# A change to a kernel

A Trainium2 kernel in Tile. Each change is traced through the code before it is run; then its result is given, and at the end why.

## The inputs

From the reference program:

~~~python
D_MODEL = 1024
BATCH = 1
SEQ = 512
DEPTH = 2
MEM_LEN = 256
HEAD_DIM = 64
DIFF_HEADS = 4
DIFF_QK = 32
DIFF_V = 2 * DIFF_QK
MLA_HEADS = 4
MLA_Q_RANK = 256
MLA_KV_RANK = 128
MLA_NOPE = 64
MLA_ROPE = 32
MLA_V = 64
SWA_Q_HEADS = 8
SWA_KV_HEADS = 2
SWA_GROUP = SWA_Q_HEADS // SWA_KV_HEADS
SWA_WINDOW = 128
D_MIX = DIFF_HEADS * DIFF_V + MLA_HEADS * MLA_V + SWA_Q_HEADS * HEAD_DIM
IN_SIZES = [DIFF_HEADS * 2 * DIFF_QK, DIFF_HEADS * 2 * DIFF_QK, DIFF_HEADS * DIFF_V,
            MLA_Q_RANK, MLA_KV_RANK, MLA_ROPE,
            SWA_Q_HEADS * HEAD_DIM, SWA_KV_HEADS * HEAD_DIM, SWA_KV_HEADS * HEAD_DIM]
D_IN = sum(IN_SIZES)
IN_SPLITS = [int(v) for v in np.cumsum(IN_SIZES)[:-1]]
X_HEADS = 4
X_HEAD_DIM = D_MODEL // X_HEADS
D_FF = -(-8 * D_MODEL // (3 * 256)) * 256
N_ALIBI = DIFF_HEADS + SWA_Q_HEADS
QBLK = 128
ROPE_THETA = 10000.0
EPS = 1e-6
N_MEM = 256
MIX_HALF = D_MODEL // 2
A_HEADS = 4
A_HEAD_DIM = MIX_HALF // A_HEADS
PAD_MULTIPLE = 2048
def setup_inputs(seed=0):
    out = dict(first_inputs(seed))
    for name, value in second_inputs(seed + 1).items():
        if name != "x":
            out[name + "_2"] = value
    return out
def setup_inputs(seed=0):
    import zlib
    import numpy as np
    out = dict(_drawn_inputs(seed))
    spreads = {}
    factors = {'diff_head_g': 2.928,
     'mla_q_norm_g': 8.0,
     'mla_kv_norm_g': 8.0,
     'g_x_pre': 3.226,
     'g_x_post': 2.923,
     'g_ffn_pre': 2.871,
     'g_ffn_post': 3.966,
     'mem_norm_g_2': 8.0,
     'mix_norm_g_2': 4.55,
     'xattn_norm_g_2': 8.0,
     'mlp_norm_g_2': 4.621,
     'ev_q_norm_g_2': 8.0,
     'ev_k_norm_g_2': 8.0,
     'ev_conv_b_2': 3.495,
     'ev_gate_a_b_2': 8.0,
     'ev_gate_x_b_2': 8.0,
     'od_scale_2': 4.84,
     'xa_q_norm_g_2': 8.0,
     'xa_k_norm_g_2': 8.0}
    for name, (base, spread) in spreads.items():
        noise = np.random.default_rng([zlib.crc32(name.encode()), seed]).standard_normal(out[name].shape)
        drawn = base * np.exp(spread * noise) if base else spread * noise
        out[name] = __import__('jax').numpy.asarray(drawn.astype(out[name].dtype))
    for name, factor in factors.items():
        out[name] = (out[name] * factor).astype(out[name].dtype)
    return out
~~~

## The kernel

This version passes the check below. Parts that the changes do not touch are left out, as marked.

~~~python
import math
from contextlib import ExitStack
import numpy as np
import concourse.bass as bass
import concourse.tile as tile
from concourse import mybir
from concourse._compat import with_exitstack
F32 = mybir.dt.float32
F32R = mybir.dt.float32r
I32 = mybir.dt.int32
AF = mybir.ActivationFunctionType
ALU = mybir.AluOpType
AX = mybir.AxisListType
P = 128
S = 512
NT = S // P
D = 1024
KD = D // P
MEM = 256
# ... lines 20 to 37 left out
for _ in range(4):
# ... lines 39 to 43 left out
    cols = {}
# ... lines 45 to 48 left out
    sl = np.zeros((P, 6))
# ... lines 50 to 79 left out
def two_blocks(ctx: ExitStack, tc: tile.TileContext, I, out):
# ... lines 81 to 95 stand in the diff
        cnt[0] += 1
# ... lines 97 to 114 stand in the diff
    nsm = _SMALL.shape[1]
# ... lines 116 to 120 left out
    ident = cs("ident")
# ... lines 122 to 127 left out
    def load_x(src, after=None):
# ... lines 129 to 133 left out
    def load_bcast(row, after=None):
        t = r4([P, D], F32, "gb")
        hold(t, after)
# ... lines 137 to 143 stand in the diff
        v = sm(n, "var")
        if add is None:
            nc.gpsimd.tensor_scalar(v, ssq, inv, EPS, op0=ALU.mult, op1=ALU.add)
        else:
            nc.vector.scalar_tensor_tensor(
                out=v, in0=ssq, scalar=inv, in1=add, op0=ALU.mult, op1=ALU.add)
        r = sm(n, "rstd")
        nc.gpsimd.tensor_tensor(out=r, in0=v, in1=nhalf[:, :n], op=ALU.pow)
        return r
# ... lines 153 to 171 stand in the diff
            (eng or nc.vector).tensor_tensor(out=l, in0=src, in1=h.bitcast(F32), op=ALU.subtract)
        else:
            nc.scalar.activation(h, src, AF.Copy, scale=gain)
            nc.vector.scalar_tensor_tensor(
                out=l, in0=src, scalar=gain, in1=h.bitcast(F32), op0=ALU.mult, op1=ALU.subtract)
    def sq_halves(src, h, ssq):
        for hf in range(2):
# ... lines 179 to 188 left out
    def norm_halves(src, gb, out_half, tag, ssq=None, h=None):
        if h is None:
            h = [r2([P, S], F32, "h") for _ in range(2)]
        if ssq is None:
            ssq = sm(2, "ssq")
            sq_halves(src, h, ssq)
        r = rstd2(ssq, 1.0 / D)
        for j in range(2):
            a, b = j * 512, j * 512 + 512
            nc.vector.scalar_tensor_tensor(
                out=h[j], in0=src[:, a:b], scalar=r, in1=gb[:, a:b], op0=ALU.mult, op1=ALU.mult)
            pt = ps(tag, "tr")
# ... lines 201 to 211 stand in the diff
            prenorm_tile(x[t], gb, act, t, tag)
        return act
    def load_chunk(pieces, nk=2, ncols=512):
        raw = rawp.tile([P, nk, ncols], F32, tag="raw", name=nm("raw"))
        for (p0, p1), (c0, c1), ap in pieces:
            nc.sync.dma_start(out=raw[p0:p1, :, c0:c1], in_=ap)
        H = wp.tile([P, nk, ncols], F32R, tag="w", name=nm("wH"))
        L = wp.tile([P, nk, ncols], F32R, tag="w", name=nm("wL"))
# ... lines 220 to 222 left out
    def cols_of(w, ranges, row0=0, nk=2):
        n = sum(b - a for a, b in ranges)
        def src(kc):
            pieces, c = [], 0
            for a, b in ranges:
                r0 = row0 + kc * nk * P
                ap = w[r0:r0 + nk * P, a:b].rearrange("(k p) n -> p k n", p=P)
                pieces.append(((0, P), (c, c + b - a), ap))
                c += b - a
            return load_chunk(pieces, nk, n)
        src.nk = nk
        return src, n
    def three(o, wh, wl, ah, al, first, last, a_mode):
        if a_mode:
            mm(o, wh, ah, first, False)
            mm(o, wh, al, False, False)
            mm(o, wl, ah, False, last)
        else:
# ... lines 241 to 247 stand in the diff
        nk = getattr(src, "nk", 2)
        nkc = act.nk // nk
        banks = banks_of(tag, len(groups), "pA")
        ch = {}
        for a, b in ([(0, T // 2), (T // 2, T)] if halves else [(0, T)]):
            for kc in range(nkc):
                if kc not in ch:
                    ch[kc] = src(kc)
                H, L = ch[kc]
                for g, (c0, c1) in enumerate(groups):
                    for k2 in range(nk):
                        k = kc * nk + k2
                        three(banks[g][:, a:b], H[:, k2, c0:c1], L[:, k2, c0:c1],
# ... lines 261 to 267 stand in the diff
        nk = getattr(src, "nk", 2)
        nkc = act.nk // nk
        korder = korder or list(range(nkc))
        banks = banks_of(tag, nt, "pB")
        ch = {}
        def go(t, i):
            if i not in ch:
                ch[i] = src(korder[i])
            H, L = ch[i]
            for k2 in range(nk):
                k = korder[i] * nk + k2
                three(banks[t][:, :b - a], H[:, k2, a:b], L[:, k2, a:b],
                      act.h(k, t * P, (t + 1) * P), act.l(k, t * P, (t + 1) * P),
                      i == 0 and k2 == 0, i == nkc - 1 and k2 == nk - 1, False)
        if t_outer:
            for t in range(nt):
                for i in range(nkc):
                    go(t, i)
                evac(t, banks[t])
        else:
            for i in range(nkc):
                for t in range(nt):
                    go(t, i)
            for t in range(nt):
                evac(t, banks[t])
    def slab_AB(srcn, act, a_groups, evac_a, b_cols, evac_b):
# ... lines 294 to 304 stand in the diff
        q = [sm(2, "ssq2") for _ in range(NT)]
# ... lines 306 to 312 stand in the diff
                    nc.scalar.activation(junk, yt, AF.Square, accum_out=q[t][:, hf:hf + 1])
                    eng = nc.gpsimd if hf == 0 else nc.vector
                    eng.tensor_tensor(out=yt, in0=yt, in1=gb[:, a:b], op=ALU.mult)
                else:
                    nc.scalar.activation(junk, bank, AF.Square, accum_out=q[t][:, hf:hf + 1])
                    nc.vector.tensor_tensor(out=yt, in0=bank, in1=gb[:, a:b], op=ALU.mult)
                if hf == 1:
                    r = rstd2(q[t], 1.0 / D)
                    ssq = sm(2, "ssqx")
                    h = [r2([P, S], F32, "h") for _ in range(2)] if nxt is not None else None
# ... lines 323 to 337 stand in the diff
            a, b = hf * 512, hf * 512 + 512
            def f(t, bank):
                xs = x[t][:, a:b]
                nc.vector.tensor_tensor(out=xs, in0=bank, in1=xs, op=ALU.add)
                if nxt is not None:
                    junk = r2([P, S], F32, "sqj")
                    nc.scalar.activation(junk, xs, AF.Square, accum_out=q[t][:, hf:hf + 1])
# ... lines 345 to 353 stand in the diff
    def distances():
        pos = I["positions"]
        pp = sm(NT, "pos_p", I32)
# ... lines 357 to 381 left out
        pp = sm(NT, "pos_p", I32)
# ... lines 383 to 412 left out
    def mem_norm(memrow, grow, after=None):
        gb = load_bcast(grow, after)
        act = Act(8, MEM, "mem")
        for t in range(MEM // P):
# ... lines 417 to 433 stand in the diff
            slab_A(cols_of(wkv, [(h * 256, h * 256 + 256)], nk=4), act, ev, tag)
# ... lines 435 to 451 stand in the diff
                        nc.tensor.transpose(pt[:, i * 256 + t * P:i * 256 + (t + 1) * P],
                                            kn[t][:, gg * P:(gg + 1) * P], ident)
# ... lines 454 to 457 left out
    def head_norm(bank, dst, nh, hd):
        ssq = sm(nh, "hssq")
# ... lines 460 to 462 left out
        r = rstd_of(ssq, nh, 1.0 / hd)
        for h in range(nh):
            nc.vector.tensor_scalar(dst[:, h * hd:(h + 1) * hd], bank[:, h * hd:(h + 1) * hd],
# ... lines 466 to 494 stand in the diff
        cos, sin = tabs
# ... lines 496 to 506 left out
        nc.vector.tensor_reduce(out=lsum, in_=lpr.rearrange("p (a b) -> p a b", a=2),
# ... lines 508 to 521 stand in the diff
        nc.vector.tensor_scalar(hg, hg, 1.0 - lam_init, None, op0=ALU.mult)
# ... lines 523 to 528 left out
        def ev_cq(g, bank):
            H, L = r2([P, S], F32R, "cqH"), r2([P, S], F32R, "cqL")
            put_hl(H, L, bank, gain=qsc[:, 2 + g:3 + g])
            for r in range(2):
                h = 2 * g + r
                move(sq[h // 4][0:64, h % 4, :], H[64 * r:64 * r + 64, :])
                move(sq[h // 4][64:128, h % 4, :], L[64 * r:64 * r + 64, :])
# ... lines 536 to 542 stand in the diff
            r = rstd_of(ssq, 1, 1.0 / n)
            nc.vector.tensor_scalar(lat, bank[:, c0:c0 + n], r, None, op0=ALU.mult)
            tp = ps(tag, "ltr")
            for k in range(n // P):
                nc.tensor.transpose(tp[:, k * P:(k + 1) * P], lat[:, k * P:(k + 1) * P], ident)
            for k in range(n // P):
                h, l = dst(k)
                put_hl(h[:, t * P:(t + 1) * P], l[:, t * P:(t + 1) * P], tp[:, k * P:(k + 1) * P],
                       gain=gains[:, k:k + 1])
# ... lines 552 to 577 left out
        vt = [r4([P, 2, 384], F32, "vt") for _ in range(2)]
        ckH, ckL = r2([P, S], F32R, "ckvH"), r2([P, S], F32R, "ckvL")
        def ev_s1(t, bank):
            nc.scalar.copy(vt[t // 2][:, t % 2, :], bank[:, 0:384])
            latent(bank, 384, 128, lambda k: (ckH, ckL), gkv, t)
        slab_B(cols_of(w, [(512, 768), (1824, 1952), (1024, 1152)]), act, ev_s1)
        def va(kt, h):
            return vt[kt // 2][:, kt % 2, h * 64:(h + 1) * 64]
        def vc(kt, g):
            return vt[kt // 2][:, kt % 2, 256 + g * 64:256 + (g + 1) * 64]
        stacks = []
        def slab_diff(j):
            dq, dk = a8([P, 4, S], F32R, "dq"), a8([P, 4, S], F32R, "dk")
            def ev(g, bank):
                H, L = r2([P, S], F32R, "dH"), r2([P, S], F32R, "dL")
# ... lines 593 to 600 left out
        mix = Act(8, S, "mix")
        ndt = distances()
        slope8 = cs("swaslope")
        def swa_tile(t):
            k0, k1 = max(0, (t - 1) * P), min(S, (t + 2) * P)
            n = k1 - k0
            nkt = n // P
            m0 = k0 - (t - 1) * P
# ... lines 609 to 626 stand in the diff
                nc.vector.tensor_tensor(out=nmm, in0=nmx, in1=nsink[:, 4 * g:4 * g + 4], op=ALU.min)
                dd = sm(4, "dd")
                nc.gpsimd.tensor_tensor(out=dd, in0=nmm, in1=sink[:, 4 * g:4 * g + 4], op=ALU.add)
                es = sm(4, "es")
# ... lines 631 to 656 stand in the diff
        swa_tile(0)
        swa_tile(1)
        slab_diff(1)
# ... lines 660 to 675 stand in the diff
                        nc.vector.tensor_tensor_reduce(
                            out=pm[m], in0=sc, in1=ndt[t], scale=-DIFF_SLOPES[h], scalar=BIG,
# ... lines 678 to 682 left out
                    nc.vector.scalar_tensor_tensor(out=cc, in0=cc, scalar=ss[:, 0:1], in1=nlam,
                                                   op0=ALU.mult, op1=ALU.mult)
# ... lines 685 to 703 stand in the diff
            nc.scalar.activation(sqr, tb, AF.Square)
            ssq = sm(8, "dssq")
            nc.vector.tensor_reduce(out=ssq, in_=sqr.rearrange("p (a b) -> p a b", b=64),
# ... lines 707 to 710 left out
            rr = rstd_of(ssq, 8, 1.0 / 64, add=e0)
            on = r2([P, S], F32, "don")
# ... lines 713 to 719 stand in the diff
        diff_pair(0)
# ... lines 721 to 727 left out
        for t in range(NT):
            ts_ = slice(t * P, (t + 1) * P)
            qp = ps("mm", "mqp")
# ... lines 731 to 737 left out
            kp = ps("mm", "mkp")
# ... lines 739 to 741 left out
            nc.scalar.copy(ks[:, :, 0:64], kp3[:, :, 0:64])
            nc.gpsimd.tensor_copy(ks[:, :, 64:96],
# ... lines 744 to 750 stand in the diff
                put_hl(dst[0][:96, :, ts_], dst[1][:96, :, ts_], t3[:96], gain=scl)
# ... lines 752 to 789 stand in the diff
        wo = I["w_out"][l]
        def src_out(a):
            def src(kc):
# ... lines 793 to 797 left out
                return load_chunk([
                    ((64 * g, 64 * g + 64), (0, 512),
# ... lines 800 to 806 stand in the diff
        qT = {}
        for hf in range(2):
            qt = [r4([P, 2, S], F32, "xq") for _ in range(2)]
            def ev(g, bank, hf=hf, qt=qt):
# ... lines 811 to 814 left out
        act3, nx = next_norm(I["g_ffn_pre"][l])
# ... lines 816 to 820 left out
        accs = None
        res = None
        for ci, (s0, s1) in enumerate(chunks):
            f = Act(2 * (s1 - s0), S, "f")
            for s in range(s0, s1):
                def ev(g, bank, s=s, st={}):
# ... lines 827 to 832 left out
                    nc.scalar.activation(sg, st[j], AF.Silu)
# ... lines 834 to 840 stand in the diff
                if first:
# ... lines 842 to 853 stand in the diff
                    nx(t, ssq, h)
                    if spill is not None:
# ... lines 856 to 858 left out
    def even_layer(act):
        w = I["ev_w_in_2"][0]
# ... lines 861 to 873 stand in the diff
                    scalar=BIG, op0=ALU.add, op1=ALU.min, accum_out=nmx)
                ss = sm(1, "ess")
                nc.scalar.activation(p[:, :n], p[:, :n], AF.Exp, scale=-1.0, bias=nmx, accum_out=ss)
# ... lines 877 to 883 stand in the diff
                if t % 2 == 0:
# ... lines 885 to 900 stand in the diff
        nl, al = sm(4, "nl"), sm(4, "al")
# ... lines 902 to 912 left out
        nc.vector.tensor_tensor(out=lu, in0=lu, in1=z, op=ALU.add)
# ... lines 914 to 923 stand in the diff
        xc = [xcp[:, g, :] for g in range(4)]
        def ev_xr(g, bank):
            xp = r4([P, S + 4], F32, "xp")
# ... lines 927 to 930 left out
            for j in range(1, 4):
                nc.vector.scalar_tensor_tensor(
                    out=xc[g], in0=xp[:, 1 + j:1 + j + S], scalar=cw[:, 4 * j + g:4 * j + g + 1],
                    in1=xc[g], op0=ALU.mult, op1=ALU.add)
# ... lines 935 to 941 stand in the diff
            nc.scalar.activation(ti[:, g, :], px, AF.Tanh, scale=0.5, bias=hxb[:, g:g + 1])
# ... lines 943 to 961 left out
        def ev_gate(g, bank):
# ... lines 963 to 971 left out
            put_hl(mix.h(4 + g), mix.l(4 + g), gx, eng=nc.gpsimd)
        slab_A(cols_of(w, [(2048, 2560)]), act, ev_gate)
# ... lines 974 to 985 stand in the diff
        v = a8([P, 4, S], F32, "ev")
        def ev_v(t, bank):
            nc.scalar.copy(v[:, t, :], bank)
        slab_B(cols_of(w, [(1024, 1536)]), act, ev_v)
        logc = a8([P, 4, S], F32, "logc")
        nc.sync.dma_start(out=logc, in_=I["c_logc"].rearrange("(k p) n -> p k n", p=P))
# ... lines 992 to 998 stand in the diff
        return act2, kv
    def odd_layer():
        gb = load_bcast(I["mix_norm_g_2"][1])
# ... lines 1002 to 1004 left out
        for t in range(NT):
            def put(j, p3, t=t):
                if j == 0:
# ... lines 1008 to 1014 stand in the diff
# ... lines 1015 to 1018 left out
        for g, wnd in enumerate(POOL_WINDOWS):
# ... lines 1020 to 1036 left out
            dT.append(e)
# ... lines 1038 to 1044 stand in the diff
                        mm(o[:, gg * 256:(gg + 1) * 256], dT[g][:, k, t * P:(t + 1) * P],
# ... lines 1046 to 1052 left out
    def second_rest(l, act2, kv, last):
        kT, v = kv
        oT = Act(8, S, "yo")
# ... lines 1056 to 1068 stand in the diff
                qT[(2 * hf + g // 2, g % 2)] = qt[g // 2][:, g % 2, :]
            cross_heads([2 * hf, 2 * hf + 1], lambda h, kk: qT[(h, kk)], kT, v, oT)
        act3, nx = next_norm(I["mlp_norm_g_2"][l])
        wo = I["xa_w_o_2"][l]
        out_residual([cols_of(wo, [(0, 512)]), cols_of(wo, [(512, 1024)])], oT, None, nx)
        w1, w2 = I["mlp_w1_2"][l], I["mlp_w2_2"][l]
        for c in range(4):
            f = Act(8, S, "m")
            for s in range(2):
                def ev(g, bank, s=s):
                    k = 4 * s + g
                    rl = r2([P, S], F32, "rl")
                    nc.scalar.activation(rl, bank, AF.Relu)
# ... lines 1082 to 1088 stand in the diff
                out_residual(srcs, f)
            else:
                out_residual(srcs, f, None, last)
# ... lines 1092 to 1098 left out
    act2, kv = even_layer(act)
    second_rest(0, act2, kv, None)
    act2, kv = odd_layer()
# ... lines 1102 to 1129 left out
~~~

## The check

Each version is built for the chip and then run in the instruction-level simulator with its race detector on. The run must end, and the outputs must be finite and agree with the reference within bounds. A version can fail by a data race, a semaphore race, a deadlock, NaN or inf, wrong values, a read of memory that it has not written, or a refusal by the build. The simulator fills memory that was never written with NaN and refuses most reads of bytes that still belong to an earlier tile. Tile gives a tile its slot at its first write; tiles of one tag take their slots in the order in which the code first writes them, while other ready work may be reordered; a deadlock over slots is found when the kernel is built.

## Change 1, to the kernel above

~~~diff
--- before.py
+++ after.py
@@ -81,15 +81,19 @@
     nc = tc.nc
     ctx.enter_context(nc.allow_non_contiguous_dma(reason="column slices"))
     const = ctx.enter_context(tc.tile_pool(name="const", bufs=1))
-    a8p = ctx.enter_context(tc.tile_pool(name="a8", bufs=10))
-    ring = ctx.enter_context(tc.tile_pool(name="ring", bufs=11))
-    r2p = ctx.enter_context(tc.tile_pool(name="r2", bufs=11))
+    a8p = ctx.enter_context(tc.tile_pool(name="a8", bufs=8))
+    ring = ctx.enter_context(tc.tile_pool(name="ring", bufs=10))
+    r2p = ctx.enter_context(tc.tile_pool(name="r2", bufs=6))
+    pp_ = ctx.enter_context(tc.tile_pool(name="pp", bufs=8))
+    ptp = ctx.enter_context(tc.tile_pool(name="ptp", bufs=2))
     wp = ctx.enter_context(tc.tile_pool(name="wp", bufs=10))
     rawp = ctx.enter_context(tc.tile_pool(name="raw", bufs=3))
-    smp = ctx.enter_context(tc.tile_pool(name="sm", bufs=40))
+    smp = ctx.enter_context(tc.tile_pool(name="sm", bufs=24))
+    slp = ctx.enter_context(tc.tile_pool(name="sl", bufs=14))
     rop = ctx.enter_context(tc.tile_pool(name="ro", bufs=3))
-    mmp = ctx.enter_context(tc.tile_pool(name="mmp", bufs=2, space=bass.MemoryType.PSUM))
-    atp = ctx.enter_context(tc.tile_pool(name="atp", bufs=6, space=bass.MemoryType.PSUM))
+    PS = bass.MemoryType.PSUM
+    psp = {n: ctx.enter_context(tc.tile_pool(name="ps" + n, bufs=b, space=PS))
+           for n, b in (("mm", 2), ("sc", 3), ("tp", 2), ("ob", 1))}
     drp = ctx.enter_context(tc.tile_pool(name="drp", bufs=1, space=bass.MemoryType.DRAM))
     cnt = [0]
     def nm(s):
@@ -97,18 +101,25 @@
         return f"{s}_{cnt[0]}"
     def r4(shape, dtype=F32, s="r4"):
         return ring.tile(shape, dtype, tag="r4", name=nm(s))
+    def pt8(shape, dtype=F32, s="pt"):
+        return ptp.tile(shape, dtype, tag="pt", name=nm(s))
+    def p2(shape, dtype=F32, s="p"):
+        return pp_.tile(shape, dtype, tag="p", name=nm(s))
     def a8(shape, dtype=F32, s="a8"):
         return a8p.tile(shape, dtype, tag="a8", name=nm(s))
     def r2(shape, dtype=F32, s="r2"):
         return r2p.tile(shape, dtype, tag="r2", name=nm(s))
     def sm(n, s="sm", dtype=F32):
         return smp.tile([P, n], dtype, tag="sm", name=nm(s))
+    def sl(n, s="sl", dtype=F32):
+        return slp.tile([P, n], dtype, tag="sl", name=nm(s))
     def ro(n, s="ro"):
         return rop.tile([P, n], F32, tag="ro", name=nm(s))
     def ps(tag, s="ps"):
-        return (mmp if tag == "mm" else atp).tile([P, 512], F32, tag=tag, name=nm(s))
+        return psp[tag].tile([P, 512], F32, tag=tag, name=nm(s))
     def banks_of(kind, n, s):
-        tags = ["mm", "mm", "att", "att"] if kind == "mix" else [kind] * 4
+        tags = {"A": ["mm", "mm", "tp", "tp"], "B": ["sc", "sc", "sc", "ob"],
+                "mm": ["mm", "mm"]}[kind]
         return [ps(tags[i], s) for i in range(n)]
     def mm(o, a, b, start, stop_):
         nc.tensor.matmul(o, a, b, start=start, stop=stop_)
@@ -137,7 +148,7 @@
         nc.sync.dma_start(out=t, in_=row.partition_broadcast(P))
         return t
     def load_col(row, n, s="gcol"):
-        t = sm(n, s)
+        t = sl(n, s)
         nc.sync.dma_start(out=t, in_=row.rearrange("(k p) -> p k", p=P))
         return t
     def rstd_of(ssq, n, inv, add=None):
@@ -153,19 +164,21 @@
     class Act:
         def __init__(self, nk=8, ntok=S, s="act"):
             self.nk, self.ntok = nk, ntok
+            self.per = 4 if ntok == S else 8
+            new = a8 if ntok == S else pt8
             self.H, self.L = [], []
-            for a in range(0, nk, 4):
-                n = min(4, nk - a)
-                if ntok == S:
-                    self.H.append(a8([P, n, ntok], F32R, s + "H"))
-                    self.L.append(a8([P, n, ntok], F32R, s + "L"))
-                else:
-                    self.H.append(r4([P, n, ntok], F32R, s + "H"))
-                    self.L.append(r4([P, n, ntok], F32R, s + "L"))
+            for a in range(0, nk, self.per):
+                n = min(self.per, nk - a)
+                self.H.append(new([P, n, ntok], F32R, s + "H"))
+                self.L.append(new([P, n, ntok], F32R, s + "L"))
+        def part(self, ts, j):
+            if self.per == 4:
+                return ts[j]
+            return ts[0][:, 4 * j:4 * j + 4]
         def h(self, k, a=0, b=None):
-            return self.H[k // 4][:, k % 4, a:self.ntok if b is None else b]
+            return self.H[k // self.per][:, k % self.per, a:self.ntok if b is None else b]
         def l(self, k, a=0, b=None):
-            return self.L[k // 4][:, k % 4, a:self.ntok if b is None else b]
+            return self.L[k // self.per][:, k % self.per, a:self.ntok if b is None else b]
     def put_hl(h, l, src, gain=None, eng=None):
         if gain is None:
             nc.scalar.copy(h, src)
@@ -201,11 +214,12 @@
             for i in range(4):
                 nc.tensor.transpose(pt[:, i * P:(i + 1) * P], h[j][:, i * P:(i + 1) * P], ident)
             out_half(j, pt.rearrange("p (k n) -> p k n", k=4))
-    def prenorm_tile(src, gb, act, t, tag="att", ssq=None, h=None):
+    def prenorm_tile(src, gb, act, t, tag="tp", ssq=None, h=None):
         def put(j, p3):
-            put_hl(act.H[j][:, :, t * P:(t + 1) * P], act.L[j][:, :, t * P:(t + 1) * P], p3)
+            put_hl(act.part(act.H, j)[:, :, t * P:(t + 1) * P],
+                   act.part(act.L, j)[:, :, t * P:(t + 1) * P], p3)
         norm_halves(src, gb, put, tag, ssq, h)
-    def prenorm(row, tag="att"):
+    def prenorm(row, tag="tp"):
         gb = load_bcast(row)
         act = Act()
         for t in range(NT):
@@ -241,7 +255,7 @@
             mm(o, ah, wh, first, False)
             mm(o, ah, wl, False, False)
             mm(o, al, wh, False, last)
-    def slab_A(srcn, act, evac, tag="mix", halves=False, groups=None):
+    def slab_A(srcn, act, evac, tag="A", halves=False, groups=None):
         src, n = srcn
         T = act.ntok
         groups = groups or [(i * P, (i + 1) * P) for i in range(n // P)]
@@ -261,7 +275,7 @@
                               act.h(k, a, b), act.l(k, a, b), k == 0, k == act.nk - 1, True)
         for g in range(len(groups)):
             evac(g, banks[g])
-    def slab_B(srcn, act, evac, tag="mix", cols=None, t_outer=False, korder=None):
+    def slab_B(srcn, act, evac, tag="A", cols=None, t_outer=False, korder=None):
         src, n = srcn
         nt = act.ntok // P
         a, b = cols or (0, n)
@@ -294,11 +308,10 @@
         src, n = srcn
         ch = [src(kc) for kc in range(act.nk // 2)]
         hold = lambda kc: ch[kc]
-        slab_B((hold, n), act, evac_b, "mix", cols=b_cols)
-        slab_A((hold, n), act, evac_a, "att", groups=a_groups)
+        slab_B((hold, n), act, evac_b, "A", cols=b_cols)
+        slab_A((hold, n), act, evac_a, "B", groups=a_groups)
     def y_tiles():
-        prs = [a8([P, 2, D], F32, "y") for _ in range(NT // 2)]
-        return [prs[t // 2][:, t % 2, :] for t in range(NT)]
+        return [[p2([P, S], F32, "y") for _ in range(2)] for _ in range(NT)]
     def out_postnorm(srcs, act, grow, korder=None, nxt=None, accs=None, after=None):
         gb = load_bcast(grow, after)
         y = accs or y_tiles()
@@ -306,7 +319,7 @@
         def evac(hf):
             a, b = hf * 512, hf * 512 + 512
             def f(t, bank):
-                yt = y[t][:, a:b]
+                yt = y[t][hf]
                 junk = r2([P, S], F32, "sqj")
                 if accs is not None:
                     nc.vector.tensor_tensor(out=yt, in0=bank, in1=yt, op=ALU.add)
@@ -323,15 +336,15 @@
                     for c in range(2):
                         xs = x[t][:, c * 512:c * 512 + 512]
                         nc.vector.scalar_tensor_tensor(
-                            out=xs, in0=y[t][:, c * 512:c * 512 + 512], scalar=r, in1=xs,
+                            out=xs, in0=y[t][c], scalar=r, in1=xs,
                             op0=ALU.mult, op1=ALU.add)
                         if nxt is not None:
                             nc.scalar.activation(h[c], xs, AF.Square, accum_out=ssq[:, c:c + 1])
                     if nxt is not None:
                         nxt(t, ssq, h)
             return f
-        slab_B(srcs[0], act, evac(0), "mix", korder=korder)
-        slab_B(srcs[1], act, evac(1), "att", t_outer=True, korder=korder)
+        slab_B(srcs[0], act, evac(0), "A", korder=korder)
+        slab_B(srcs[1], act, evac(1), "B", t_outer=True, korder=korder)
     def out_residual(srcs, act, korder=None, nxt=None):
         q = [sm(2, "ssqr") for _ in range(NT)] if nxt is not None else None
         def evac(hf):
@@ -345,9 +358,9 @@
                     if hf == 1:
                         nxt(t, q[t], None)
             return f
-        slab_B(srcs[0], act, evac(0), "mix", korder=korder)
-        slab_B(srcs[1], act, evac(1), "att", t_outer=nxt is not None, korder=korder)
-    def next_norm(row, tag="mm", after=None):
+        slab_B(srcs[0], act, evac(0), "A", korder=korder)
+        slab_B(srcs[1], act, evac(1), "B", t_outer=nxt is not None, korder=korder)
+    def next_norm(row, tag="tp", after=None):
         gb = load_bcast(row, after)
         act = Act()
         return act, (lambda t, ssq, h: prenorm_tile(x[t], gb, act, t, tag, ssq, h))
@@ -417,17 +430,20 @@
             m = r4([P, D], F32, "memraw")
             hold(m, after)
             nc.sync.dma_start(out=m, in_=memrow[t * P:(t + 1) * P, :])
-            prenorm_tile(m, gb, act, t, "att")
+            prenorm_tile(m, gb, act, t, "tp")
         return act
     def mem_v(act, wkv, tag):
-        v = [[r2([P, 512], F32, "xv") for _ in range(2)] for _ in range(2)]
+        v = [r4([P, 2, 512], F32, "xv") for _ in range(2)]
         for hf in range(2):
             def ev(t, bank, hf=hf):
-                nc.scalar.copy(v[t][hf], bank)
+                nc.scalar.copy(v[t][:, hf, :], bank)
             slab_B(cols_of(wkv, [(D + hf * 512, D + hf * 512 + 512)]), act, ev, tag)
         return v
+    def kT_tiles():
+        pr = [r4([P, 4, MEM], F32, "xk") for _ in range(2)]
+        return [pr[h // 2][:, 2 * (h % 2):2 * (h % 2) + 2, :] for h in range(4)]
     def kv_first(act, wkv, tag="mm"):
-        kT = [r2([P, 2, MEM], F32, "xk") for _ in range(4)]
+        kT = kT_tiles()
         for h in range(4):
             def ev(g, bank, h=h):
                 nc.scalar.copy(kT[h][:, g, :], bank[:, :MEM])
@@ -435,17 +451,17 @@
         return kT, mem_v(act, wkv, tag)
     def kv_second(act, wkv, qg, kg, tag="mm"):
         gk, gq = load_col(kg, 2), load_col(qg, 2)
-        g2 = sm(2, "g2")
+        g2 = sl(2, "g2")
         nc.vector.scalar_tensor_tensor(
             out=g2, in0=gk, scalar=X_SCALE, in1=gq, op0=ALU.mult, op1=ALU.mult)
-        kT = [r2([P, 2, MEM], F32, "xk") for _ in range(4)]
+        kT = kT_tiles()
         for hf in range(2):
             kn = [r2([P, 512], F32, "kn") for _ in range(2)]
             def ev(t, bank):
                 head_norm(bank, kn[t], 2, 256)
             slab_B(cols_of(wkv, [(hf * 512, hf * 512 + 512)]), act, ev, tag)
             for g in range(2):
-                pt = ps("att", "ktr")
+                pt = ps("tp", "ktr")
                 for i in range(2):
                     gg = 2 * g + i
                     for t in range(2):
@@ -466,29 +482,29 @@
                                     r[:, h:h + 1], None, op0=ALU.mult)
     def cross_heads(heads, qT, kT, v, oT):
         for h in heads:
-            pt = r4([P, 2, S], F32, "xpt")
+            pt = pt8([P, 2, S], F32, "xpt")
             for t in range(NT):
-                sc = ps("att", "xs")
+                sc = ps("sc", "xs")
                 for kk in range(2):
                     mm(sc[:, :MEM], qT(h, kk)[:, t * P:(t + 1) * P],
                        kT[h][:, kk, :], kk == 0, kk == 1)
                 nm_ = sm(1, "xnm")
                 nc.vector.tensor_reduce(out=nm_, in_=sc[:, :MEM], op=ALU.max, axis=AX.X, negate=True)
-                p = r2([P, MEM], F32, "xp")
+                p = p2([P, MEM], F32, "xp")
                 ss = sm(1, "xss")
                 nc.scalar.activation(p, sc[:, :MEM], AF.Exp, bias=nm_, accum_out=ss)
                 rr = sm(1, "xrr")
                 nc.vector.reciprocal(rr, ss)
                 nc.vector.tensor_scalar(p, p, rr, None, op0=ALU.mult)
-                tp = ps("att", "xtr")
+                tp = ps("tp", "xtr")
                 for kk in range(2):
                     nc.tensor.transpose(tp[:, kk * P:(kk + 1) * P], p[:, kk * P:(kk + 1) * P], ident)
                 nc.vector.tensor_copy(pt[:, :, t * P:(t + 1) * P],
                                       tp[:, :256].rearrange("p (k n) -> p k n", k=2))
             for m in range(2):
-                o = ps("att", "xo")
+                o = ps("ob", "xo")
                 for kk in range(2):
-                    mm(o, v[kk][h // 2][:, (h % 2) * 256 + m * P:(h % 2) * 256 + (m + 1) * P],
+                    mm(o, v[kk][:, h // 2, (h % 2) * 256 + m * P:(h % 2) * 256 + (m + 1) * P],
                        pt[:, kk, :], kk == 0, kk == 1)
                 put_hl(oT.h(2 * h + m), oT.l(2 * h + m), o)
     def first_layer(l, act, tabs, xsrc, nxt_row, spill):
@@ -508,14 +524,14 @@
                                 op=ALU.add, axis=AX.X)
         lex = sm(2, "lex")
         nc.scalar.activation(lex, lsum, AF.Exp)
-        nlam = sm(1, "nlam")
+        nlam = sl(1, "nlam")
         nc.vector.tensor_tensor(out=nlam, in0=lex[:, 1:2], in1=lex[:, 0:1], op=ALU.subtract)
         nc.vector.tensor_scalar(nlam, nlam, -lam_init, None, op0=ALU.add)
-        sink = sm(8, "sink")
+        sink = sl(8, "sink")
         nc.sync.dma_start(out=sink, in_=I["swa_sinks"][l].partition_broadcast(P))
-        nsink = sm(8, "nsink")
+        nsink = sl(8, "nsink")
         nc.vector.tensor_scalar(nsink, sink, -1.0, None, op0=ALU.mult)
-        hg = sm(1, "hg")
+        hg = sl(1, "hg")
         hrow = I["diff_head_g"][l].rearrange("(p k) -> p k", k=1)
         nc.sync.dma_start(out=hg[0:64, :], in_=hrow)
         nc.sync.dma_start(out=hg[64:128, :], in_=hrow)
@@ -536,7 +552,7 @@
         slab_A(cols_of(w, [(1184, 1696)]), act, ev_cq, halves=True)
         cqH, cqL = r4([P, 2, S], F32R, "cqTH"), r4([P, 2, S], F32R, "cqTL")
         krot = const.tile([P, NT, 32], F32, name=nm("krot"))
-        def latent(bank, c0, n, dst, gains, t, tag="att"):
+        def latent(bank, c0, n, dst, gains, t, tag="tp"):
             lat = r2([P, n], F32, "lat")
             ssq = sm(1, "lssq")
             nc.scalar.activation(lat, bank[:, c0:c0 + n], AF.Square, accum_out=ssq)
@@ -609,18 +625,19 @@
             ndm = r2([P, 384], F32, "ndm")
             nc.gpsimd.tensor_tensor(out=ndm[:, :n], in0=ndt[t][:, k0:k1],
                                     in1=cs("swamask")[:, m0:m0 + n], op=ALU.add)
-            ob = ps("att", "swo")
+            ob = ps("ob", "swo")
             for g in range(2):
-                pr = [r4([P, 2, 384], F32, "swp") for _ in range(2)]
+                pr = [p2([P, 384], F32, "swp") for _ in range(4)]
+                pt = pt8([P, 3, S], F32, "swpt")
                 nmx = sm(4, "nmx")
                 for i in range(4):
                     h = 4 * g + i
-                    sc = ps("att", "sws")
+                    sc = ps("sc", "sws")
                     for part in range(2):
                         mm(sc[:, :n], sq[g][:, i, t * P:(t + 1) * P], sk[:, 2 * g + part, k0:k1],
                            part == 0, part == 1)
                     nc.vector.tensor_tensor_reduce(
-                        out=pr[i // 2][:, i % 2, :n], in0=sc[:, :n], in1=ndm[:, :n],
+                        out=pr[i][:, :n], in0=sc[:, :n], in1=ndm[:, :n],
                         scale=-SWA_SLOPES[h], scalar=BIG, op0=ALU.add, op1=ALU.min,
                         accum_out=nmx[:, i:i + 1])
                 nmm = sm(4, "nmm")
@@ -631,26 +648,26 @@
                 nc.scalar.activation(es, dd, AF.Exp)
                 ss = sm(4, "ss")
                 for i in range(4):
-                    pp = pr[i // 2][:, i % 2, :n]
+                    pp = pr[i][:, :n]
                     nc.scalar.activation(pp, pp, AF.Exp, scale=-1.0, bias=nmm[:, i:i + 1],
                                          accum_out=ss[:, i:i + 1])
                 rr = sm(4, "rr")
                 nc.vector.tensor_tensor(out=rr, in0=ss, in1=es, op=ALU.add)
                 nc.vector.reciprocal(rr, rr)
                 for i in range(4):
-                    pp = pr[i // 2][:, i % 2, :n]
+                    pp = pr[i][:, :n]
                     nc.vector.tensor_scalar(pp, pp, rr[:, i:i + 1], None, op0=ALU.mult)
                 for kt in range(nkt):
-                    tp = ps("att", "swt")
+                    tp = ps("tp", "swt")
                     for i in range(4):
                         nc.tensor.transpose(tp[:, i * P:(i + 1) * P],
-                                            pr[i // 2][:, i % 2, kt * P:(kt + 1) * P], ident)
-                    pt = r2([P, S], F32, "swpt")
+                                            pr[i][:, kt * P:(kt + 1) * P], ident)
                     if kt % 2 == 0:
-                        nc.scalar.copy(pt, tp)
+                        nc.scalar.copy(pt[:, kt, :], tp)
                     else:
-                        nc.vector.tensor_copy(pt, tp)
-                    mm(ob[64 * g:64 * g + 64, :], vc(k0 // P + kt, g), pt, kt == 0, kt == nkt - 1)
+                        nc.vector.tensor_copy(pt[:, kt, :], tp)
+                    mm(ob[64 * g:64 * g + 64, :], vc(k0 // P + kt, g), pt[:, kt, :],
+                       kt == 0, kt == nkt - 1)
             o3 = ob.rearrange("p (i n) -> p i n", i=4)
             put_hl(mix.H[1][:, :, t * P:(t + 1) * P], mix.L[1][:, :, t * P:(t + 1) * P], o3)
         slab_diff(0)
@@ -660,16 +677,16 @@
         swa_tile(2)
         swa_tile(3)
         def diff_pair(j):
-            s0all = sm(8, "s0all")
-            ob = ps("mm", "dfo")
+            s0all = sl(8, "s0all")
+            ob = ps("ob", "dfo")
             for r in range(2):
                 h = 2 * j + r
-                pt = [r4([P, 2, S], F32, "dpt") for _ in range(2)]
+                pt = pt8([P, 4, S], F32, "dpt")
                 for t in range(NT):
-                    pm = [r2([P, S], F32, "dp") for _ in range(2)]
+                    pm = [p2([P, S], F32, "dp") for _ in range(2)]
                     ss = sm(2, "dss")
                     for m in range(2):
-                        sc = ps("att", "dfs")
+                        sc = ps("sc", "dfs")
                         dq, dk = stacks[j]
                         mm(sc, dq[:, 2 * r + m, t * P:(t + 1) * P], dk[:, 2 * r + m, :], True, True)
                         nmx = sm(1, "dnm")
@@ -685,19 +702,18 @@
                     nc.gpsimd.tensor_copy(s0all[:, t * 2 + r:t * 2 + r + 1], ss[:, 0:1])
                     nc.vector.scalar_tensor_tensor(out=pm[0], in0=pm[1], scalar=cc,
                                                    in1=pm[0], op0=ALU.mult, op1=ALU.add)
-                    tp = ps("att", "dft")
+                    tp = ps("tp", "dft")
                     for kt in range(4):
                         nc.tensor.transpose(tp[:, kt * P:(kt + 1) * P],
                                             pm[0][:, kt * P:(kt + 1) * P], ident)
                     t3 = tp.rearrange("p (k n) -> p k n", k=4)
-                    for c in range(2):
-                        nc.scalar.copy(pt[c][:, :, t * P:(t + 1) * P], t3[:, 2 * c:2 * c + 2, :])
+                    nc.scalar.copy(pt[:, :, t * P:(t + 1) * P], t3)
                 for kt in range(4):
-                    mm(ob[64 * r:64 * r + 64, :], va(kt, h), pt[kt // 2][:, kt % 2, :],
+                    mm(ob[64 * r:64 * r + 64, :], va(kt, h), pt[:, kt, :],
                        kt == 0, kt == 3)
             oT = r2([P, S], F32, "doT")
             nc.scalar.copy(oT, ob)
-            tb = ps("att", "dtb")
+            tb = ps("tp", "dtb")
             for t in range(NT):
                 nc.tensor.transpose(tb[:, t * P:(t + 1) * P], oT[:, t * P:(t + 1) * P], ident)
             sqr = r2([P, S], F32, "dsq")
@@ -713,7 +729,7 @@
             nc.vector.tensor_tensor(
                 out=on.rearrange("p (a b) -> p a b", b=64), in0=tb.rearrange("p (a b) -> p a b", b=64),
                 in1=rr.unsqueeze(2).to_broadcast([P, 8, 64]), op=ALU.mult)
-            tf = ps("att", "dtf")
+            tf = ps("tp", "dtf")
             for t in range(NT):
                 nc.tensor.transpose(tf[:, t * P:(t + 1) * P], on[:, t * P:(t + 1) * P], ident)
             put_hl(mix.h(j), mix.l(j), tf, gain=hg)
@@ -744,7 +760,7 @@
                                   krot[:, t, :].unsqueeze(1).to_broadcast([P, 4, 32]))
             nc.scalar.copy(mv[:, t, :].rearrange("p (h d) -> p h d", h=4), kp3[:, :, 64:128])
             for src, dst, scl in ((qs, mqT, MLA_SCALE), (ks, mkT, None)):
-                tp = ps("att", "mtr")
+                tp = ps("tp", "mtr")
                 for h in range(4):
                     nc.tensor.transpose(tp[:96, h * P:(h + 1) * P], src[:, h, :], ident)
                 t3 = tp.rearrange("p (h n) -> p h n", h=4)
@@ -752,38 +768,36 @@
         diff_pair(1)
         marks = {}
         for j in range(2):
-            ob = ps("mm", "mo")
+            ob = ps("ob", "mo")
             for r in range(2):
                 h = 2 * j + r
-                pt = [r4([P, 2, S], F32, "mpt") for _ in range(2)]
+                pt = pt8([P, 4, S], F32, "mpt")
                 for t in range(NT):
-                    sc = ps("att", "ms")
+                    sc = ps("sc", "ms")
                     three(sc, mkT[0][:96, h, :], mkT[1][:96, h, :],
                           mqT[0][:96, h, t * P:(t + 1) * P], mqT[1][:96, h, t * P:(t + 1) * P],
                           True, True, False)
                     nmx = sm(1, "mnm")
                     nc.vector.tensor_reduce(out=nmx, in_=sc, op=ALU.max, axis=AX.X, negate=True)
-                    p = r2([P, S], F32, "mp")
+                    p = p2([P, S], F32, "mp")
                     ss = sm(1, "mss")
                     nc.scalar.activation(p, sc, AF.Exp, bias=nmx, accum_out=ss)
                     rr = sm(1, "mrr")
                     nc.vector.reciprocal(rr, ss)
                     marks[(h, t)] = rr
                     nc.vector.tensor_scalar(p, p, rr, None, op0=ALU.mult)
-                    tp = ps("att", "mt")
+                    tp = ps("tp", "mt")
                     for kt in range(4):
                         nc.tensor.transpose(tp[:, kt * P:(kt + 1) * P], p[:, kt * P:(kt + 1) * P],
                                             ident)
                     t3 = tp.rearrange("p (k n) -> p k n", k=4)
-                    for c in range(2):
-                        if t % 2 == 0:
-                            nc.scalar.copy(pt[c][:, :, t * P:(t + 1) * P], t3[:, 2 * c:2 * c + 2, :])
-                        else:
-                            nc.vector.tensor_copy(pt[c][:, :, t * P:(t + 1) * P],
-                                                  t3[:, 2 * c:2 * c + 2, :])
+                    if t % 2 == 0:
+                        nc.scalar.copy(pt[:, :, t * P:(t + 1) * P], t3)
+                    else:
+                        nc.vector.tensor_copy(pt[:, :, t * P:(t + 1) * P], t3)
                 for kt in range(4):
                     mm(ob[64 * r:64 * r + 64, :], mv[:, kt, h * 64:(h + 1) * 64],
-                       pt[kt // 2][:, kt % 2, :], kt == 0, kt == 3)
+                       pt[:, kt, :], kt == 0, kt == 3)
             put_hl(mix.h(2 + j), mix.l(2 + j), ob)
         mact = mem_norm(I["mem"][0], I["g_x_mem"][l], marks[(2, 0)])
         load_x(xsrc, marks[(3, 0)])
@@ -800,7 +814,7 @@
                      wo[512 + g * 256 + i0 * 64:512 + g * 256 + (i0 + 2) * 64, a:a + 512].rearrange(
                          "(k p) n -> p k n", p=64)) for g in range(2)])
             return src, 512
-        act2, nx = next_norm(I["g_x_pre"][l], "att", marks[(3, 3)])
+        act2, nx = next_norm(I["g_x_pre"][l], "tp", marks[(3, 3)])
         out_postnorm([src_out(0), src_out(512)], mix, I["g_mix_post"][l], [2, 3, 0, 1], nx, after=marks[(3, 2)])
         kT, v = kv_first(mact, I["w_xkv"][l])
         oT = Act(8, S, "xo")
@@ -834,7 +848,7 @@
                     nc.vector.tensor_tensor(out=sg, in0=st[g], in1=sg, op=ALU.mult)
                     put_hl(f.h(k), f.l(k), sg, eng=nc.gpsimd)
                 slab_A(cols_of(wi, [(s * 256, s * 256 + 256), (D_FF + s * 256, D_FF + s * 256 + 256)]),
-                       act3, ev, tag=("mix", "att")[s % 2], halves=(s == 0))
+                       act3, ev, tag=("A", "B")[s % 2], halves=(s == 0))
             srcs = [cols_of(wf, [(hf * 512, hf * 512 + 512)], row0=s0 * 256) for hf in range(2)]
             if ci < len(chunks) - 1:
                 first = accs is None
@@ -842,12 +856,12 @@
                     accs = y_tiles()
                 for hf in range(2):
                     def ev(t, bank, hf=hf, first=first):
-                        a = accs[t][:, hf * 512:hf * 512 + 512]
+                        a = accs[t][hf]
                         if first:
                             nc.scalar.copy(a, bank)
                         else:
                             nc.vector.tensor_tensor(out=a, in0=bank, in1=a, op=ALU.add)
-                    slab_B(srcs[hf], f, ev, tag=("mix", "att")[hf])
+                    slab_B(srcs[hf], f, ev, tag=("A", "B")[hf])
             else:
                 res, nx = next_norm(nxt_row)
                 def nxs(t, ssq, h, nx=nx):
@@ -861,13 +875,13 @@
         qg, kg = load_col(I["ev_q_norm_g_2"][0], 1), load_col(I["ev_k_norm_g_2"][0], 1)
         mix = Act(8, S, "emix")
         def dil_head(h):
-            pt = a8([P, 4, S], F32, "ept")
+            pt = pt8([P, 4, S], F32, "ept")
             for t in range(NT):
                 n = (t + 1) * P
-                sc = ps("att", "es")
+                sc = ps("sc", "es")
                 mm(sc[:, :n], qT[0][:, h, t * P:(t + 1) * P], kTt[0][:, h, :n],
                    True, True)
-                p = r2([P, S], F32, "ep")
+                p = p2([P, S], F32, "ep")
                 nmx = sm(1, "enm")
                 nc.vector.tensor_tensor_reduce(
                     out=p[:, :n], in0=sc[:, :n], in1=logc[:, t, :n], scale=-DIL_SCALE,
@@ -877,7 +891,7 @@
                 rr = sm(1, "err")
                 nc.vector.reciprocal(rr, ss)
                 nc.vector.tensor_scalar(p[:, :n], p[:, :n], rr, None, op0=ALU.mult)
-                tp = ps("att", "et")
+                tp = ps("tp", "et")
                 for kt in range(t + 1):
                     nc.tensor.transpose(tp[:, kt * P:(kt + 1) * P], p[:, kt * P:(kt + 1) * P], ident)
                 t3 = tp.rearrange("p (k n) -> p k n", k=4)
@@ -885,16 +899,16 @@
                     nc.scalar.copy(pt[:, 0:t + 1, t * P:(t + 1) * P], t3[:, 0:t + 1, :])
                 else:
                     nc.vector.tensor_copy(pt[:, 0:t + 1, t * P:(t + 1) * P], t3[:, 0:t + 1, :])
-            o = ps("att", "eo")
+            o = ps("ob", "eo")
             for kt in range(4):
                 mm(o[:, kt * P:], v[:, kt, h * P:(h + 1) * P], pt[:, kt, kt * P:], kt == 0, kt == 3)
             put_hl(mix.h(h), mix.l(h), o)
-        cw = sm(16, "cw")
+        cw = sl(16, "cw")
         nc.sync.dma_start(out=cw.rearrange("p (j g) -> p j g", j=4),
                           in_=I["ev_conv_w_2"][0].rearrange("j (g p) -> p j g", p=P))
         cb = load_col(I["ev_conv_b_2"][0], 4)
         gab, gxb = load_col(I["ev_gate_a_b_2"][0], 4), load_col(I["ev_gate_x_b_2"][0], 4)
-        hab, hxb = sm(4, "hab"), sm(4, "hxb")
+        hab, hxb = sl(4, "hab"), sl(4, "hxb")
         nc.vector.tensor_scalar(hab, gab, 0.5, None, op0=ALU.mult)
         nc.vector.tensor_scalar(hxb, gxb, 0.5, None, op0=ALU.mult)
         lam = load_col(I["ev_lambda_2"][0], 4)
@@ -914,10 +928,10 @@
         nc.vector.tensor_tensor(out=lu, in0=lu, in1=ee, op=ALU.mult)
         sp = sm(4, "sp")
         nc.vector.scalar_tensor_tensor(out=sp, in0=nl, scalar=0.0, in1=lu, op0=ALU.max, op1=ALU.add)
-        sp4, nsp4 = sm(4, "sp4"), sm(4, "nsp4")
+        sp4, nsp4 = sl(4, "sp4"), sl(4, "nsp4")
         nc.vector.tensor_scalar(sp4, sp, 4.0, None, op0=ALU.mult)
         nc.vector.tensor_scalar(nsp4, sp, -4.0, None, op0=ALU.mult)
-        wga, wgx = r2([P, 4, P], F32, "wga"), r2([P, 4, P], F32, "wgx")
+        wga, wgx = p2([P, 4, P], F32, "wga"), p2([P, 4, P], F32, "wgx")
         nc.sync.dma_start(out=wga, in_=I["ev_gate_a_w_2"][0].rearrange("g c d -> c g d"))
         nc.sync.dma_start(out=wgx, in_=I["ev_gate_x_w_2"][0].rearrange("g c d -> c g d"))
         xcp = a8([P, 4, S], F32, "xc")
@@ -935,7 +949,7 @@
         slab_A(cols_of(w, [(1536, 2048)]), act, ev_xr, halves=True)
         ta, ti, tt = (a8([P, 4, S], F32, n) for n in ("ta", "ti", "tt"))
         for g in range(4):
-            pa, px = ps("att", "ga"), ps("att", "gx")
+            pa, px = ps("sc", "ga"), ps("sc", "gx")
             mm(pa, wga[:, g, :], xc[g], True, True)
             mm(px, wgx[:, g, :], xc[g], True, True)
             nc.scalar.activation(ta[:, g, :], pa, AF.Tanh, scale=0.5, bias=hab[:, g:g + 1])
@@ -974,12 +988,12 @@
         qT, kTt = [], []
         for s, (dst, g) in enumerate(((qT, qg), (kTt, kg))):
             dst.append(a8([P, 4, S], F32, "eq"))
-            nrm = [r2([P, S], F32, "en") for _ in range(NT)]
+            nrm = [p2([P, S], F32, "en") for _ in range(NT)]
             def ev(t, bank, nrm=nrm):
                 head_norm(bank, nrm[t], 4, P)
             slab_B(cols_of(w, [(s * 512, s * 512 + 512)]), act, ev)
             for h in range(4):
-                tp = ps("att", "etr")
+                tp = ps("tp", "etr")
                 for t in range(NT):
                     nc.tensor.transpose(tp[:, t * P:(t + 1) * P], nrm[t][:, h * P:(h + 1) * P], ident)
                 nc.scalar.activation(dst[0][:, h, :], tp, AF.Copy, scale=g)
@@ -992,7 +1006,7 @@
         for h in range(4):
             dil_head(h)
         mact = mem_norm(I["mem_2"][0], I["mem_norm_g_2"])
-        act2, nx = next_norm(I["xattn_norm_g_2"][0], "att")
+        act2, nx = next_norm(I["xattn_norm_g_2"][0])
         wo = I["ev_w_out_2"][0]
         out_residual([cols_of(wo, [(0, 512)]), cols_of(wo, [(512, 1024)])], mix, [2, 3, 0, 1], nx)
         kv = kv_second(mact, I["xa_w_kv_2"][0], I["xa_q_norm_g_2"][0], I["xa_k_norm_g_2"][0])
@@ -1008,7 +1022,7 @@
                     nc.scalar.copy(hTt[j][:, :, t * P:(t + 1) * P], p3)
                 else:
                     nc.vector.tensor_copy(hTt[j][:, :, t * P:(t + 1) * P], p3)
-            norm_halves(x[t], gb, put, "att")
+            norm_halves(x[t], gb, put, "tp")
         pw = a8([P, 4, 2, 256], F32, "pw")
         for g in range(4):
             nc.sync.dma_start(out=pw[:, g], in_=I["od_pool_w_2"][0, g].rearrange("(k p) n -> p k n", p=P))
@@ -1038,7 +1052,7 @@
         act2, nx = next_norm(I["xattn_norm_g_2"][1])
         for t in range(NT):
             for hf in range(2):
-                o = ps("att", "po")
+                o = ps("sc", "po")
                 for gg in range(2):
                     g = 2 * hf + gg
                     for k in range(2):
@@ -1056,13 +1070,13 @@
         qT = {}
         wq = I["xa_w_q_2"][l]
         for hf in range(2):
-            nrm = [r2([P, S], F32, "yn") for _ in range(NT)]
+            nrm = [p2([P, S], F32, "yn") for _ in range(NT)]
             def ev(t, bank, nrm=nrm):
                 head_norm(bank, nrm[t], 2, 256)
             slab_B(cols_of(wq, [(hf * 512, hf * 512 + 512)]), act2, ev)
             qt = [r4([P, 2, S], F32, "yq") for _ in range(2)]
             for g in range(4):
-                tp = ps("att", "ytr")
+                tp = ps("tp", "ytr")
                 for t in range(NT):
                     nc.tensor.transpose(tp[:, t * P:(t + 1) * P], nrm[t][:, g * P:(g + 1) * P], ident)
                 nc.scalar.copy(qt[g // 2][:, g % 2, :], tp)
@@ -1082,7 +1096,7 @@
                     nc.vector.tensor_tensor(out=rl, in0=rl, in1=rl, op=ALU.mult)
                     put_hl(f.h(k), f.l(k), rl, eng=nc.gpsimd)
                 c0 = c * 1024 + s * 512
-                slab_A(cols_of(w1, [(c0, c0 + 512)]), act3, ev, tag=("mix", "att")[s],
+                slab_A(cols_of(w1, [(c0, c0 + 512)]), act3, ev, tag=("A", "B")[s],
                        halves=(c == 0 and s == 0))
             srcs = [cols_of(w2, [(hf * 512, hf * 512 + 512)], row0=c * 1024) for hf in range(2)]
             if c < 3:
~~~

### Trace

1. Diff in order.
- Pools: a8 10→8, ring 11→10, r2 11→6, sm 40→24. New are pp (8), ptp (2) and sl (14). PSUM pools mm 2 and att 6 become mm 2, sc 3, tp 2, ob 1.
- Helpers `pt8`, `p2`, `sl`. `ps` indexes `psp[tag]`. `banks_of` maps "A" to mm,mm,tp,tp and "B" to sc,sc,sc,ob.
- `load_col` moves to `sl`. `Act` gains `per`: 4 for 512 tokens, 8 (pt8) for memory.
- `prenorm_tile`, `prenorm`, `slab_A`, `slab_B`, `slab_AB`, `next_norm`: new tag defaults.
- `y_tiles` becomes eight p2 tiles, indexed `y[t][hf]`.
- `mem_v`, `kT_tiles`: r4 tiles of 4 KiB.
- `cross_heads`, `swa_tile`, `diff_pair`, MLA, `dil_head`: scores in sc, transposes in tp, outputs in ob, probabilities in p2, transposed ones in pt8.
- `latent` default tag att→tp.
- Long-lived small tiles go to `sl`. wga, wgx and the nrm tiles go to p2.

2. Space. PSUM: 2+3+2+1 = 8 tiles of [P, 512] fp32, 2 KiB each. The Trainium skill (PSUM) gives 8 banks of 2 KiB per partition, so it fills exactly. SBUF per partition: a8 80→64 KiB, r4 44→40, r2 22→12, pp +16, ptp +16 (8 KiB each, [P,4,512] or [P,8,256]). The net change is +2 KiB, and 40 small slots become 38. Const is left out, so no total is formed.

3. `Act` with `per` 8: nk=8 at 256 tokens gives one H and one L. `part(ts, j)` returns `ts[0][:, 4*j:4*j+4]`, so j=0 gives 0:4 and j=1 gives 4:8. `h(7)` is `H[0][:, 7]`. All are written by the two `put` calls per tile before any read. Indexing closes.

4. kT: `pr[h // 2][:, 2*(h%2):...+2, :]`; h=0 takes rows 0:2 of tile 0 and h=3 takes 2:4 of tile 1. mem_v: `v[t][:, hf, :]` is written and `v[kk][:, h // 2, ...]` is read, with the same meaning. Closed.

5. y tiles: eight p2 tiles fill pp. In `out_postnorm`, hf 0 writes four and hf 1 writes the others, t by t. Does p2 serve anything else while they live? The printed evac takes r2 for sqj and h, so none there. When y is first taken, earlier p2 tiles are probability tiles already consumed by their transposes. Closed.

6. ob has one bank. `swa_tile` opens `swo`, both g groups write it in separate halves, and put_hl reads it before the next tile's first write. `diff_pair` copies ob to oT before `tb`. In slab "B", the fourth bank is ob; its evac in `out_postnorm` takes tp for the transposes and no ob. Closed.

7. tp has two slots and is also two of the four banks of "A". Question: does any evac under "A" ask for a tp tile while banks 2 and 3 are both unread? `out_postnorm` hf 0 has only sqj and vector or gpsimd work, so no. Query and key norms call `head_norm` only, with transposes after the slab. That part closes. The `latent` caller remains:
`slab_B(cols_of(w, [(512, 768), (1824, 1952), (1024, 1152)]), act, ev_s1)`.
Default tag is "A", nt = 4, so banks are mm, mm, tp, tp. `t_outer` is False, so the matmuls write all four before `evac(0, banks[0])`. Both tp slots are then held.

8. First trip, t=0. `ev_s1` copies 384 columns to vt and calls `latent(bank, 384, 128, lambda k: (ckH, ckL), gkv, t)`. Its default is now `tag="tp"`. lat0 (r2) is written by the Square and scaled. `tp = ps(tag, "ltr")` is first written by `nc.tensor.transpose(tp[:, ...], lat...)`. That is a third tp tile; it needs bank 2 or bank 3 released.

9. Could evac(2) run early and release bank 2? Its reads of bank 2 are the vt copy, `nc.scalar.activation(lat, bank[:, c0:c0 + n], AF.Square, ...)` and `tensor_scalar(lat, bank[...], r, ...)`. The last two write lat2, a tile of tag r2. Independent work may be reordered, so with r2 slots free this looks possible; the first-write order of r2 must be checked.

10. r2 first writes in code order from here: lat0; then, at the end of trip 0, `put_hl(h[:, t*P:(t+1)*P], l[...], tp[...], gain=...)` with h = ckH and l = ckL, both `r2([P, S], F32R, ...)` created just before the slab and not written until this point; then lat1, lat2, lat3. A slot is given at first write and the order within a tag is kept. So lat1 stands behind ckL, which reads ltr0, and lat2 stands behind lat1.

11. The cycle: ltr0 needs a tp slot; the slot is freed when bank 2 (or bank 3) has had its last read; that read writes lat2 (or lat3); lat2 comes after ckH and ckL in tag r2; ckH is written from ltr0. Free r2 slots do not break it, since the order is what blocks. In the middle trip, t=1 sits in mm, so finishing it would free no tp bank, and its lat1 is blocked as well. Trip t=3 has the same bank kind as t=2. Before the change `latent` used att with 6 slots, two of them banks, leaving four spare, so ltr0 got a slot at once.

12. The earlier call sites of `latent` lie in left-out lines (552 to 577). Those for cq would write r4 tiles, not r2, and so might not block in this way. Nothing there alters step 11, because `ev_s1` and its slab call are fully printed.

13. Remaining places. a8 at 8 slots: act holds four while `slab_diff` and mix add more, and where sq and sk live is left out, so no count is formed. ptp at 2: mact takes both slots, and `cross_heads` pt tiles follow the last kv matmul; `mem_norm` follows the MLA pt tiles, which are consumed first. Closed. wga and wgx stay in p2 with four nrm tiles: six of eight, leaving two for p. Closed. Gate products pa, px take two of three sc banks per trip. Closed.

14. Weighing: the slot cycle through tp and r2 in `ev_s1` lies in the first layer, does not depend on timing, and is met when the kernel is built. The a8 pressure is only possible and ends in the same kind of failure. No value or space fault was found ahead of it. The forecast is a deadlock over slots, found at build.

Verdict before the run: it deadlocks (chance of passing: 6 in 100).

### Result

The version deadlocked.

~~~text
DeadlockException: Deadlock detected!
Tile ltr_156_941 (needed by I-942, InstMatmult from kernel.py::563) is waiting for a slot of tag 'tp' of pool 'pstp' (bufs=2); all of that tag's slots are held by pB_138_802, pB_139_803.
Tile wH_457_1956 (needed by I-1958, InstTensorCopy from kernel.py::234) is waiting for a slot of tag 'w' of pool 'wp' (bufs=10); all of that tag's slots are held by wH_197_1033, wH_200_1064, wH_285_1379, wH_288_1410, wH_454_1950, wL_198_1034, wL_201_1065, wL_286_1380, wL_289_1411, wL_455_1951.
Tile pA_195_1029 (needed by I-1049, InstMatmult from kernel.py::125) is waiting for a slot of tag 'mm' of pool 'psmm' (bufs=2); all of that tag's slots are held by pA_194_1028, pB_137_801.
Tile raw_734_2820 (needed by I-2821, InstDMACopy from kernel.py::231) is waiting for a slot of tag 'raw' of pool 'raw' (bufs=3); all of that tag's slots are held by raw_456_1954, raw_728_2758, raw_731_2789.
Tile sws_217_1153 (needed by I-1154, InstMatmult from kernel.py::125) is waiting for a slot of tag 'sc' of pool 'pssc' (bufs=3); all of that tag's slots are held by sws_214_1141, sws_215_1145, sws_216_1149.
If the tiles on a line above must be live at the same time, raise bufs= for their tag or give some of them another tag.
  line 1140, in kernel: with tile.TileContext(nc) as tc:
~~~

## Trying a fix

Steps 7 to 11 found it: `ltr_156_941` is the first transpose of `latent` in `ev_s1`, the full tag 'tp' is held by banks 2 and 3, `pB_138_802` and `pB_139_803`, and `pB_137_801` keeps an mm slot. `latent` can take a tag outside list "A"; 'sc' has three slots.

~~~diff
--- before.py
+++ after.py
@@ -553,5 +553,5 @@
         cqH, cqL = r4([P, 2, S], F32R, "cqTH"), r4([P, 2, S], F32R, "cqTL")
         krot = const.tile([P, NT, 32], F32, name=nm("krot"))
-        def latent(bank, c0, n, dst, gains, t, tag="tp"):
+        def latent(bank, c0, n, dst, gains, t, tag="sc"):
             lat = r2([P, n], F32, "lat")
             ssq = sm(1, "lssq")
~~~

Slab "A" takes no sc bank, so each `ltr` tile gets a slot while four banks wait, and its `put_hl` frees it. PSUM stays at eight banks. The other message lines are probably followers. The main risk is a second fault: a8 has 8 slots, and if the MLA operands `mqT` and `mkT` likely take four beside `mix` and the second `dq`, `dk`, ten would be wanted before `diff_pair(1)` ends. Chance of passing: 50 in 100.

The patched version passed the check.

The patched version passed, not run on a chip. The run bears out moving `ltr` to 'sc', not the likely r2 link. The patch cures the fault and keeps the split; the transposes of `latent` now share sc with the scores, the "B" banks and the `ga`, `gx` and `po` tiles. The forecast's ten a8 tiles guessed at left-out lines; the pass at 8 slots shows no such deadlock. No other printed place calls for mending.

## Why change 1 failed

The deciding rule is the stated one on slots: a tile takes its slot at its first write, and a full tag gives one only after the last use of a tile that holds it. Tiles of one tag are also first written in code order, which likely keeps the later banks from being read early. Before the change att had four slots beyond the two that were banks, so the transpose never waited for a bank.

On a chip. The build stops while the instructions are being ordered, so no program exists and nothing reaches a chip.

The trace in hindsight. Steps 7 to 11 decided it, and the cause is the real one. The r2 order of steps 10 and 11 fits the message, which does not name r2.

Step 13 is false: "wga and wgx stay in p2 with four nrm tiles: six of eight, leaving two for p". In the code the last reads of wga and wgx precede the nrm writes, and the nrm transposes precede `dil_head`, so p is not limited to two by code order.

Step 1 is loose on one name: `slab_AB` has no tag default; the diff changes the literal tags that it passes to `slab_B` and `slab_A`. Step 12 rested on left-out lines and guessed that cq writes r4. The doubt about a8 in steps 13 and 14 is settled: the patched version keeps 8 slots and passes.

To carry over. When PSUM tags are split up, check for each slab whether its evacuation takes a tile of the same tag as banks still unread, and whether first-write order within another tag keeps those banks from being read early.
